# A change to a kernel

A Trainium2 kernel in Tile. Each change is traced through the code before it is run; then its result is given, and at the end why.

## The inputs

From the reference program:

~~~python
D_MODEL = 1024
BATCH = 1
SEQ = 1024
DEPTH = 1
N_MIXERS = 2
N_ATTN_LAYERS = (DEPTH + N_MIXERS - 1) // N_MIXERS
N_FOURIER_LAYERS = DEPTH // N_MIXERS
N_DIFF_HEADS = 8
DIFF_HEAD_DIM = D_MODEL // N_DIFF_HEADS // 2
DIFF_V_DIM = 2 * DIFF_HEAD_DIM
Q_BLOCK = 128
N_FOURIER_GROUPS = 4
FOURIER_GROUP_DIM = D_MODEL // N_FOURIER_GROUPS
N_EXPERT_GROUPS = 4
EXPERTS_PER_GROUP = 4
N_EXPERTS = N_EXPERT_GROUPS * EXPERTS_PER_GROUP
EXPERT_TOP_K = 2
D_EXPERT = D_MODEL // 2
N_ADA = 6
ADA_INIT_SCALE = 0.5
EPS = 1e-6
kernel_name = "hybrid_diffattn_fnet_hmoe_adaln"
_drawn_inputs = setup_inputs
def setup_inputs(seed: int = 0) -> dict:
    key = jax.random.key(seed)
    ks = jax.random.split(key, 24)
    D = D_MODEL
    def nrm(k, shape, scale):
        return jax.random.normal(k, shape, jnp.float32) * scale
    return {
        "x": nrm(ks[0], (BATCH, SEQ, D), 1.0),
        "c": nrm(ks[1], (BATCH, D), 1.0),
        "ada_w": nrm(ks[2], (DEPTH, D, N_ADA * D), ADA_INIT_SCALE * D ** -0.5),
        "ada_b": nrm(ks[3], (DEPTH, N_ADA * D), 0.02),
        "norm_mix": 1.0 + nrm(ks[4], (DEPTH, D), 0.02),
        "norm_ffn": 1.0 + nrm(ks[5], (DEPTH, D), 0.02),
        "attn_w_in": nrm(ks[6], (N_ATTN_LAYERS, D, 3 * D), D ** -0.5),
        "attn_lam_q1": nrm(ks[7], (N_ATTN_LAYERS, DIFF_HEAD_DIM), 0.1),
        "attn_lam_k1": nrm(ks[8], (N_ATTN_LAYERS, DIFF_HEAD_DIM), 0.1),
        "attn_lam_q2": nrm(ks[9], (N_ATTN_LAYERS, DIFF_HEAD_DIM), 0.1),
        "attn_lam_k2": nrm(ks[10], (N_ATTN_LAYERS, DIFF_HEAD_DIM), 0.1),
        "attn_subln": 1.0 + nrm(ks[11], (N_ATTN_LAYERS, DIFF_V_DIM), 0.02),
        "attn_w_out": nrm(ks[12], (N_ATTN_LAYERS, N_DIFF_HEADS * DIFF_V_DIM, D), (N_DIFF_HEADS * DIFF_V_DIM) ** -0.5),
        "fourier_w_in": nrm(ks[13], (N_FOURIER_LAYERS, D, D), D ** -0.5),
        "fourier_w_out": nrm(ks[14], (N_FOURIER_LAYERS, D, D), D ** -0.5),
        "router_group_w": nrm(ks[15], (DEPTH, D, N_EXPERT_GROUPS), D ** -0.5),
        "router_group_b": nrm(ks[16], (DEPTH, N_EXPERT_GROUPS), 0.01),
        "router_expert_w": nrm(ks[17], (DEPTH, D, N_EXPERT_GROUPS, EXPERTS_PER_GROUP), D ** -0.5),
        "router_expert_b": nrm(ks[18], (DEPTH, N_EXPERT_GROUPS, EXPERTS_PER_GROUP), 0.01),
        "expert_w_gate": nrm(ks[19], (DEPTH, N_EXPERTS, D, D_EXPERT), D ** -0.5),
        "expert_w_up": nrm(ks[20], (DEPTH, N_EXPERTS, D, D_EXPERT), D ** -0.5),
        "expert_w_down": nrm(ks[21], (DEPTH, N_EXPERTS, D_EXPERT, D), D_EXPERT ** -0.5),
        "norm_final": 1.0 + nrm(ks[22], (D,), 0.02),
    }
def setup_inputs(seed=0):
    import zlib
    import numpy as np
    out = dict(_drawn_inputs(seed))
    spreads = {}
    factors = {'norm_mix': 8.0,
     'norm_ffn': 5.288,
     'attn_lam_q1': 41.56,
     'attn_lam_k1': 60.744,
     'attn_lam_q2': 8.0,
     'attn_lam_k2': 8.0,
     'attn_subln': 7.882,
     'router_group_b': 8.0,
     'router_expert_b': 8.0,
     'norm_final': 8.038}
    for name, (base, spread) in spreads.items():
        noise = np.random.default_rng([zlib.crc32(name.encode()), seed]).standard_normal(out[name].shape)
        drawn = base * np.exp(spread * noise) if base else spread * noise
        out[name] = __import__('jax').numpy.asarray(drawn.astype(out[name].dtype))
    for name, factor in factors.items():
        out[name] = (out[name] * factor).astype(out[name].dtype)
    return out
~~~

## The kernel

This version passes the check below. Parts that the changes do not touch are left out, as marked.

~~~python
import concourse.bass as bass
import concourse.tile as tile
from concourse import mybir
F32 = mybir.dt.float32
F32R = mybir.dt.float32r
BF = mybir.dt.bfloat16
F16 = mybir.dt.float16
I32 = mybir.dt.int32
AF = mybir.ActivationFunctionType
OP = mybir.AluOpType
AX = mybir.AxisListType
PSUM = bass.MemoryType.PSUM
DRAM = bass.MemoryType.DRAM
P = 128
S = 1024
D = 1024
KT = D // P
TB = S // P
H = 8
DH = 64
G = 4
E = 4
NE = G * E
# ... lines 24 to 27 left out
def f(ap):
    return ap.bitcast(F32)
def build(tc, x, c, ada_w, ada_b, norm_mix, norm_ffn, w_in, lq1, lk1, lq2, lk2, subln, w_out,
# ... lines 31 to 34 left out
    ada_w = ada_w[0]
# ... lines 36 to 39 left out
    const = tc.alloc_tile_pool(name="const", bufs=1)
    dram = tc.alloc_tile_pool(name="dram", bufs=1, space=DRAM)
    od = dram.tile([H, P, S], F32, name="od")
# ... lines 43 to 55 left out
    hpool = tc.alloc_tile_pool(name="hT", bufs=1)
    hH = [hpool.tile([P, S], F32R, name="hH%d" % k) for k in range(KT)]
    hL = [hpool.tile([P, S], F32R, name="hL%d" % k) for k in range(KT)]
    wpool = tc.alloc_tile_pool(name="w", bufs=2)
    WB = 2
    negd_pool = tc.alloc_tile_pool(name="negd", bufs=1)
# ... lines 62 to 65 left out
    ps = tc.alloc_tile_pool(name="ps", bufs=1, space=PSUM)
    st = tc.alloc_tile_pool(name="start", bufs=1)
    def ps_s():
        return ps.tile([P, S], F32, name="S", bufs=2)
    def ps_mm():
        return ps.tile([P, 512], F32, name="mm", bufs=2)
    def ps_tp():
        return ps.tile([P, 4, P], F32, name="tp")
    def ps_av():
        return ps.tile([P, 512], F32, name="av")
    LD = 16
    def ld_tile():
        return st.tile([P, D], F32, name="ld", bufs=LD)
    crow = st.tile([8, P], F32, name="crow")
    nc.sync.dma_start(crow, c.rearrange("b (k p) -> (b k) p", p=P))
    xb = []
    for t in range(TB):
        xt = ld_tile()
        nc.sync.dma_start(xt, x[t * P:(t + 1) * P])
        xb.append(xt)
    rows = st.tile([32, P], F32, name="rows")
# ... lines 87 to 91 left out
    KQ = KT // NQ
    adv = ada_w[:, 0:2 * D].rearrange("(k p) (j n) -> p k j n", p=P, j=2)
# ... lines 94 to 101 left out
    Q, K, V = {}, {}, {}
    WS = {}
    def load_raw_w(h, m, raw=None):
        if raw is None:
            raw = wpool.tile([P, KT, P], F32, name="wraw", bufs=2)
# ... lines 107 to 109 left out
    def split_w(h, m, raw, pool=None, eng=nc.gpsimd):
        nb = 1 if pool else 2
        wh = (pool or wpool).tile([P, KT, P], F32R, name="wh", bufs=nb)
        wl = (pool or wpool).tile([P, KT, P], F32R, name="wl", bufs=nb)
        nc.scalar.copy(wh, raw)
        eng.tensor_tensor(wl, raw, f(wh), op=OP.subtract)
        WS[h, m] = (wh, wl)
# ... lines 117 to 121 left out
    idn = st.tile([P, P], F32, name="idn")
# ... lines 123 to 128 left out
    condc = const.tile([P, KT], F32, name="condc")
    cond = st.tile([P, KT], F32, name="cond")
# ... lines 131 to 134 left out
    xT = st.tile([P, KT, S], F32, name="xT")
    ss = st.tile([P, TB], F32, name="ss")
    rst = st.tile([P, TB], F32, name="rst")
    def square(t):
        nc.scalar.activation(ps_s(), xb[t], AF.Square, accum_out=ss[:, t:t + 1])
    def macc_step(qt, k):
        a = aw[qt, k]
        if k == 0:
            MA[qt] = st.tile([P, 2, QC], F32, name="macc", bufs=1)
            nc.vector.tensor_scalar(MA[qt], a, condc[:, 0:1], None, op0=OP.mult)
        else:
            nc.vector.scalar_tensor_tensor(MA[qt], a, condc[:, k:k + 1], MA[qt], op0=OP.mult, op1=OP.add)
    MA = {}
    pc = ps_av()
# ... lines 149 to 151 left out
    nc.scalar.activation(cond, cols[:, 0:8], AF.Exp, scale=-1.0)
    nc.vector.tensor_scalar(cond, cond, 1.0, None, op0=OP.add)
    nc.vector.reciprocal(cond, cond)
    nc.vector.tensor_tensor(condc, cond, cols[:, 0:8], op=OP.mult)
    nc.vector.scalar_tensor_tensor(negd, negd, -1.0, negd, op0=OP.mult, op1=OP.min)
    late = []
    for t in range(TB):
# ... lines 159 to 161 left out
        nc.scalar.activation(r, ss[:, t:t + 1], AF.Ln, scale=1.0 / D, bias=epst)
        nc.scalar.activation(r, r, AF.Exp, scale=-0.5)
        nc.gpsimd.tensor_scalar(xb[t], xb[t], r, 1.0, op0=OP.mult, op1=OP.mult)
        for kk in range(2):
            if t % 2 == 0:
                pt = ps_mm().rearrange("p (a b) -> p a b", b=P)
            else:
                pt = ps_tp() if kk == 0 else ps_av().rearrange("p (a b) -> p a b", b=P)
            for i in range(4):
                k = kk * 4 + i
                nc.tensor.transpose(pt[:, i], xb[t][:, k * P:(k + 1) * P], ident)
            dst = xT[:, kk * 4:kk * 4 + 4, t * P:(t + 1) * P]
            if t >= 6 and kk == 1:
                late.append((dst, pt))
            else:
                nc.vector.tensor_copy(dst, pt)
        if t == 3:
            pc = ps_av()
            nc.tensor.transpose(pc[:, 0:25], rows[0:25], ident[0:25, 0:25])
            nc.vector.tensor_copy(cols[:, 8:33], pc[:, 0:25])
    while late:
        nc.scalar.copy(*late.pop())
# ... lines 184 to 188 left out
    def mod_quarter(qt):
        pm = ps_av()
# ... lines 191 to 194 left out
        r = slice(qt * KQ, (qt + 1) * KQ)
        nc.vector.tensor_tensor(shcol[:, r], pm[:, 0:KQ], cols[:, 16 + qt * KQ:16 + (qt + 1) * KQ], op=OP.add)
        nc.vector.tensor_tensor(scol[:, r], pm[:, KQ:2 * KQ], cols[:, 24 + qt * KQ:24 + (qt + 1) * KQ], op=OP.add)
        nc.vector.scalar_tensor_tensor(scol[:, r], scol[:, r], 1.0, cols[:, 8 + qt * KQ:8 + (qt + 1) * KQ],
                                       op0=OP.add, op1=OP.mult)
        ks = range(qt * KQ, (qt + 1) * KQ)
        for k in ks:
            nc.scalar.activation(hH[k], xT[:, k], AF.Identity, scale=scol[:, k:k + 1], bias=shcol[:, k:k + 1])
            x2[k] = ld_tile()
            nc.gpsimd.tensor_scalar(x2[k], xT[:, k], scol[:, k:k + 1], shcol[:, k:k + 1],
                                    op0=OP.mult, op1=OP.add)
        for k in range(KT if qt + 1 < NQ else 0):
            macc_step(qt + 1, k)
        for k in ks:
            eng = nc.gpsimd if k < 2 * KQ + 1 else nc.vector
            eng.tensor_tensor(hL[k], x2[k], f(hH[k]), op=OP.subtract)
    def chain_mm(pq, h, m, ch, k):
        wh, wl = WS[h, m]
        n = slice(ch * 512, (ch + 1) * 512)
        for i, (w, t) in enumerate(((wh, hH), (wh, hL), (wl, hH))):
            nc.tensor.matmul(pq, w[:, k], t[k][:, n], start=(k == 0 and i == 0), stop=(k == KT - 1 and i == 2))
            yield
    def quarter_chains(qt, ms, at=None):
        for k in range(qt * KQ, (qt + 1) * KQ):
            if at and k == qt * KQ + 1:
                at()
            for i in range(3):
                for m, ch in ms:
                    wh, wl = WS[0, m]
                    w, t = ((wh, hH), (wl, hH), (wh, hL))[i]
                    nc.tensor.matmul(chains[m, ch], w[:, k], t[k][:, ch * 512:(ch + 1) * 512],
                                     start=(k == 0 and i == 0), stop=(k == KT - 1 and i == 2))
    kp, qp = ps_s(), ps_s()
    chains = {(1, 0): kp[:, 0:512], (1, 1): kp[:, 512:1024], (0, 0): qp[:, 0:512], (2, 0): ps_mm(), (2, 1): ps_mm()}
# ... lines 229 to 231 left out
    split_w(0, 2, wr[2], st, nc.vector)
# ... lines 233 to 240 left out
    lamv = st.tile([P, 4, DH], F32, name="lamv")
    for i, a in enumerate((lq1, lk1, lq2, lk2)):
        nc.sync.dma_start(lamv[:, i], bcast(a))
    lsum = st.tile([P, 2], F32, name="lsum")
    for i in range(2):
        lj = st.tile([P, DH], F32, name="lj")
        nc.vector.tensor_tensor(lj, lamv[:, 2 * i], lamv[:, 2 * i + 1], op=OP.mult)
        nc.vector.tensor_reduce(lsum[:, i:i + 1], lj, axis=AX.X, op=OP.add)
    nc.scalar.activation(lsum, lsum, AF.Exp)
    nc.vector.tensor_tensor(nlam, lsum[:, 1:2], lsum[:, 0:1], op=OP.subtract)
    nc.vector.tensor_scalar(nlam, nlam, LAM_INIT, None, op0=OP.subtract)
    zr = st.tile([P, 256], F32, name="zr")
# ... lines 253 to 256 left out
    st.release()
    at = tc.alloc_tile_pool(name="attn", bufs=1, reuse_waits="tile")
    at2 = tc.alloc_tile_pool(name="attn2", bufs=1, side="right", reuse_waits="tile")
    def evac_q(h, ch, pq):
        sc = DH ** -0.5 * 2.0 ** (h + 1)
        a = at.tile([P, 2, 512], F32R, name="Q", bufs=3)
        nc.scalar.activation(a[0:64, 0], pq[0:64], AF.Copy, scale=sc)
        nc.scalar.activation(a[64:128, 1], pq[64:128], AF.Copy, scale=sc)
        nc.vector.scalar_tensor_tensor(a[64:128, 0], pq[0:64], sc, f(a[0:64, 0]), op0=OP.mult, op1=OP.subtract)
        nc.vector.scalar_tensor_tensor(a[0:64, 1], pq[64:128], sc, f(a[64:128, 1]), op0=OP.mult, op1=OP.subtract)
        Q[h, ch] = a
    def evac_k(h, ch, pk):
        if ch == 0:
            K[h, 0] = at.tile([P, 3, S], F32R, name="K", bufs=2)
        b = K[h, ch] = K[h, 0]
        n = slice(ch * 512, (ch + 1) * 512)
        nc.scalar.copy(b[:, 0, n], pk)
        if h == 0:
            nc.scalar.copy(b[64:128, 1, n], pk[0:64])
            nc.scalar.copy(b[0:64, 2, n], pk[64:128])
        nc.vector.tensor_tensor(b[0:64, 1, n], pk[0:64], f(b[0:64, 0, n]), op=OP.subtract)
        nc.vector.tensor_tensor(b[64:128, 2, n], pk[64:128], f(b[64:128, 0, n]), op=OP.subtract)
        if h:
            nc.gpsimd.tensor_copy(b[64:128, 1, n], f(b[0:64, 0, n]))
            nc.gpsimd.tensor_copy(b[0:64, 2, n], f(b[64:128, 0, n]))
    def evac_v(h, ch, pv):
        vt = at2.tile([P, 512], F32, name="vt", tag="macc2") if (h, ch) == (H - 1, 1) else at.tile([P, 512], F32, name="vt")
# ... lines 284 to 293 stand in the diff
        V[h, ch] = v
# ... lines 295 to 301 stand in the diff
        yield
        load_split(h, 0)
        for ch in range(2):
            pq = yield from mm_gen(h, 1, ch)
            evac_k(h, ch, pq)
        pq = yield from mm_gen(h, 0, 0)
        evac_q(h, 0, pq)
        load_split(h, 2)
        pq = yield from mm_gen(h, 2, 0)
        vt = evac_v(h, 0, pq)
        pq = ps_mm()
        if h == H - 1:
            qq = ps_mm()
            for k in range(KT):
                yield from chain_mm(pq, h, 2, 1, k)
                yield from chain_mm(qq, h, 0, 1, k)
# ... lines 318 to 325 stand in the diff
            return
        for k in range(KT):
            if k == 4:
                yield from finish_v(h, 0, vt)
            yield from chain_mm(pq, h, 2, 1, k)
        vt = evac_v(h, 1, pq)
        pq = ps_mm()
        for k in range(KT):
            if k == 4:
                yield from finish_v(h, 1, vt)
            yield from chain_mm(pq, h, 0, 1, k)
# ... lines 337 to 342 stand in the diff
                next(fill_q[0][1])
                n -= 1
            except StopIteration:
                fill_q.pop(0)
    def until(d, key):
        while key not in d:
            fill(1)
    def qk(h, qb):
        ch, qo = divmod(qb, 4)
        until(K, (h, 1))
        until(Q, (h, ch))
        a = Q[h, ch]
        b = K[h, 1]
        q = slice(qo * P, (qo + 1) * P)
        slope = 2.0 ** -(h + 1)
        es, rs = [], []
        sps = [ps_s(), ps_s()]
        for m in range(2):
            for kc in range(2):
                n = slice(kc * 512, (kc + 1) * 512)
                nc.tensor.matmul(sps[m][:, n], a[:, m, q], b[:, 1 + m, n], start=True, stop=False)
        for kc in range(2):
            for m in range(2):
                n = slice(kc * 512, (kc + 1) * 512)
                r = slice(64 * m, 64 * m + 64)
                nc.tensor.matmul(sps[m][:, n], a[r, m, q], b[r, 0, n], start=False, stop=True)
        for m in range(2):
            e = at2.tile([P, S], F32, name="E", bufs=4)
            mn = at2.tile([P, 1], F32, name="mn", bufs=4)
            w0 = 896 - P * qb
            nc.vector.tensor_tensor_reduce(out=e, in0=sps[m], in1=negd[:, w0:w0 + S], op0=OP.add, op1=OP.min,
                                           scale=-slope, scalar=3.0e38, accum_out=mn)
            sm = at2.tile([P, 1], F32, name="sm", bufs=4)
            nc.scalar.activation(e, e, AF.Exp, bias=mn, scale=-1.0, accum_out=sm)
            r = at2.tile([P, 1], F32, name="r", bufs=4)
            nc.vector.reciprocal(r, sm)
# ... lines 379 to 385 stand in the diff
    AT = {}
    def tr(h, qb, a, kk):
        if qb % 2 == 0 and kk == 0:
            AT[h, qb // 2] = (at2.tile([P, KT, 256], F32R, name="aH", bufs=2),
                              at2.tile([P, KT, 256], F32R, name="aL", bufs=2))
        th, tl = AT[h, qb // 2]
        q = slice((qb % 2) * P, (qb % 2) * P + P)
        pt = ps_tp()
        for i in range(4):
            k = kk * 4 + i
            nc.tensor.transpose(pt[:, i], a[:, k * P:(k + 1) * P], ident)
        with tc.high_priority(offset=60):
            nc.scalar.copy(th[:, kk * 4:kk * 4 + 4, q], pt)
            nc.vector.tensor_tensor(tl[:, kk * 4:kk * 4 + 4, q], pt, f(th[:, kk * 4:kk * 4 + 4, q]), op=OP.subtract)
    def av(h, qp):
        until(V, (h, 0))
        until(V, (h, 1))
        th, tl = AT[h, qp]
        po = ps_av()
        o = po[:, 0:256]
        for k in range(KT):
            v = V[h, k // 4]
            vk = slice((k % 4) * P, (k % 4) * P + P)
            nc.tensor.matmul(o, v[:, 0, vk], th[:, k], start=(k == 0), stop=False)
            nc.tensor.matmul(o, v[:, 0, vk], tl[:, k], start=False, stop=False)
            nc.tensor.matmul(o, v[:, 1, vk], th[:, k], start=False, stop=(k == KT - 1))
# ... lines 412 to 417 stand in the diff
        nc.tensor.matmul(ms, onesm, sq, start=True, stop=True)
        nc.scalar.activation(sq, ms, AF.Ln, bias=epst)
# ... lines 420 to 444 stand in the diff
            nc.sync.dma_start(modd[j // 2:j // 2 + 1, (j % 2) * 512:(j % 2) * 512 + 512], bb)
    A = {}
    q1 = ps_av()
    for k in range(KT):
        for _ in chain_mm(q1, 0, 0, 1, k):
            pass
    evac_k(0, 0, chains[1, 0])
    evac_k(0, 1, chains[1, 1])
    evac_q(0, 0, chains[0, 0])
    gens = {1: qkv_gen(1)}
    next(gens[1])
    v0 = [evac_v(0, ch, chains[2, ch]) for ch in range(2)]
    A[0, 0] = qk(0, 0)
    for ch in range(2):
        for _ in finish_v(0, ch, v0[ch]):
            pass
    evac_q(0, 1, q1)
    start_order.__exit__(None, None, None)
    tc.no_sync_barrier()
    def post_consts():
        cst = at.tile([P, 3, D], F32, name="K", bufs=2)
        g1b, sh2b, s2b = (cst[:, i] for i in range(3))
        nfb = at.tile([P, D], F32, name="V", bufs=4)
        nc.sync.dma_start(g1b, bcast(modd[0:1]))
# ... lines 469 to 490 stand in the diff
        for i, h in enumerate(range(H)[hs]):
            WR[h] = raw[:, i]
    def split_wo(h):
        for i, n in enumerate(("hH%d", "hL%d")):
            WO[i].append(hpool.tile([P, D], F32R, name="wo", tag=n % h))
        if h in WRAW:
            load_wo(slice(h, h + 1), wpool.tile([P, 1, D], F32, name="wraw", bufs=2))
        if h == H - 1:
            for i in range(2):
                r = slice(i * 512, (i + 1) * 512)
                a = at2.tile([P, 512], F32, name="aw2", bufs=2)
                nc.sync.dma_start(a, w_out[:, h, r])
                nc.scalar.copy(WO[0][h][:, r], a)
# ... lines 504 to 528 stand in the diff
            for h in hs:
                for s, (w, wt) in enumerate(((oH, WO[0]), (oH, WO[1]), (oL, WO[0]))):
                    nc.tensor.matmul(py, w[:, h], wt[h][:, ns], start=(h == 0 and s == 0), stop=(h == H - 1 and s == 2))
                    yield
        def chunk(t, n, py=None):
            ns = slice(n * 512, (n + 1) * 512)
            if py is None:
                py = ps_mm()
                yield from sums(t, n, py, range(H))
            a, xt, sq, rst = st[t][2:6]
            nc.vector.tensor_tensor(a[:, ns], py, g1b[:, ns], op=OP.mult)
            nc.vector.tensor_tensor(xt[:, ns], xt[:, ns], a[:, ns], op=OP.add)
            nc.vector.tensor_tensor(a[:, ns], xt[:, ns], s2b[:, ns], op=OP.mult)
            nc.scalar.activation(py, xt[:, ns], AF.Square, accum_out=sq[:, n:n + 1])
            if n == 0:
                nc.scalar.activation(sq[:, 0:1], sq[:, 0:1], AF.Identity, scale=1.0 / D, bias=epst)
            else:
                nc.scalar.activation(rst, sq[:, 1:2], AF.Ln, scale=1.0 / D, bias=sq[:, 0:1])
                nc.scalar.activation(rst, rst, AF.Exp, scale=-0.5)
                nc.sync.dma_start(accd[t * P:(t + 1) * P], xt)
        def trans(t, kk, pt=None):
            a = st[t][2]
            if kk == 0:
# ... lines 552 to 563 stand in the diff
            nc.sync.dma_start(h2d[t * P:(t + 1) * P], a)
        def router(t, ks, pl):
# ... lines 566 to 607 stand in the diff
        write_h2(t - 1)
        c1 = chunk(t, 1)
        for _ in range(12):
            next(c1)
        yield from trans(t, 0, ps_s()[:, 0:512].rearrange("p (a b) -> p a b", b=P))
        yield from router(t - 1, range(KT), pl_tp())
        for _ in c1:
            yield
        pl = ps_s()[:, 0:20]
        yield from router(t, range(4), pl)
        yield from trans(t, 1)
        yield from router(t, range(4, KT), pl)
        a = st[t][2]
        nc.scalar.activation(a, a, AF.Copy, scale=st[t][5])
        nc.gpsimd.tensor_tensor(a, a, sh2b, op=OP.add)
        nc.sync.dma_start(h2d[t * P:(t + 1) * P], a)
        last_order.__exit__(None, None, None)
    wr20 = negd_pool.tile([P, KT, 20], F32, name="wr20")
    nc.sync.dma_start(wr20[:, :, 0:4], rgw[0].rearrange("(k p) g -> p k g", p=P))
    nc.sync.dma_start(wr20[:, :, 4:20], rew[0].rearrange("(k p) g e -> p k (g e)", p=P))
    br20 = negd_pool.tile([P, 20], F32, name="br20")
    nc.sync.dma_start(br20[:, 0:4], bcast(rgb))
# ... lines 630 to 660 stand in the diff
    NP = 12
    NSLOT = 14
    HP = 100
    NRAW = 12
    NRAW1 = 8
    NEARLY = 3
    CNT = 62
    XPH = (74, 86)
    SMM = 80
    OH = 40
    NARM = 2
    GAT = 198
# ... lines 673 to 675 left out
    def raw_tile():
        pool, nb = (mwr, NRAW1) if nrt[0] % NRAW < NRAW1 else (mw, NRAW - NRAW1)
        nrt[0] += 1
        return pool.tile([P, 1024], F32, name="wraw", bufs=nb)
    def load_raw(e, i):
        raw = raw_tile()
        if i < 8:
            src = (wg if i % 2 == 0 else wu)[0, e].rearrange("(k p) n -> p k n", p=P)
            hf, kk = i // 4, (i // 2) % 2
            nc.sync.dma_start(raw.rearrange("p (k n) -> p k n", k=4),
                              src[:, kk * 4:kk * 4 + 4, hf * 256:hf * 256 + 256])
# ... lines 687 to 694 left out
    def slots_to(n):
        while nheld[0] < n:
            WP[divmod(nheld[0], NP)] = slot_tiles()
            nheld[0] += 1
    def split_hi(e, i):
        slots_to(e * NP + i + 1)
        nc.scalar.copy(WP[e, i][0], RAW[e, i])
    def split_lo(e, i, eng=None):
        high, low = WP[e, i]
        eng = eng or (nc.gpsimd if i in PLO else nc.vector)
        eng.tensor_tensor(low, RAW[e, i], f(high), op=OP.subtract)
# ... lines 706 to 709 left out
    def raw_to(n):
        while nraw[0] < min(n, NE * NP):
            load_raw(*divmod(nraw[0], NP))
            nraw[0] += 1
    def split_to(n):
        while nsplit[0] < min(n, NE * NP):
            split_piece(*divmod(nsplit[0], NP))
            split_done(1)
    def split_done(n):
        nsplit[0] += n
        raw_to(nsplit[0] + NRAW)
    PLO = (8, 11)
    EVAC = 52
    N0 = 20
    SPL = [(0, split_hi, 4), (0, split_lo, 4), (0, split_hi, 5), (0, split_lo, 5), (2, split_hi, 6), (3, split_hi, 7),
           (30, split_lo, 6), (48, split_hi, 8), (48, split_lo, 8), (50, split_lo, 7), (50, split_hi, 10), (50, split_lo, 10),
           (69, split_hi, 9), (70, split_lo, 9), (72, split_hi, 11), (80, split_lo, 11)]
    now[0] = 64
    fill(6)
# ... lines 729 to 734 stand in the diff
    for i in range(NEARLY):
        split_hi(0, i)
        split_lo(0, i, nc.gpsimd)
    nsplit[0] = NEARLY
    fill(1 << 30)
    at.release()
    ps.release()
    negd_pool.release()
    wpool.release()
    hpool.release()
    mp = tc.alloc_tile_pool(name="moe", bufs=1, reuse_waits="tile")
    mps = tc.alloc_tile_pool(name="moep", bufs=1, space=PSUM, reuse_waits="tile")
# ... lines 747 to 814 left out
    oG = next(fm)
    ge = rtile("ge", TB, 4)
    v.tensor_tensor(ge, gl, gmax[:, :, None].to_broadcast([P, TB, 4]), op=OP.subtract)
    nc.scalar.activation(ge, ge, AF.Exp)
    next(fm)
    next(fm)
# ... lines 821 to 824 left out
    es = rtile("es", TB, E)
    v.tensor_reduce(es, t16.rearrange("p t g e -> p t e g"), axis=AX.X, op=OP.add)
    v.tensor_reduce(gw, ge, axis=AX.X, op=OP.add)
    fm = first_max("o1", es, m1)
    o1 = next(fm)
    v.reciprocal(gw, gw)
    next(fm)
    next(fm)
    lim = rtile("lim", TB, E)
    v.tensor_scalar(lim, o1, 0.5, -3.0e38, op0=OP.subtract, op1=OP.mult)
    v.tensor_tensor(es, es, lim, op=OP.min)
    fm = first_max("o2", es, m2)
    o2 = next(fm)
    v.tensor_tensor(d2, m2, m1, op=OP.subtract)
    nc.scalar.activation(d2, d2, AF.Exp)
    next(fm)
    v.memset(ob, 1.0)
    next(fm)
    t4 = rtile("t4", TB, E)
    v.tensor_tensor(t4, o1, o2, op=OP.add)
    v.tensor_scalar(w1, d2, 1.0, None, op0=OP.add)
# ... lines 846 to 857 left out
    v.scalar_tensor_tensor(pos1, ppos, 1.0, mkb, op0=OP.add, op1=OP.mult)
# ... lines 859 to 864 left out
    def gate_parts():
# ... lines 866 to 868 left out
        v.tensor_tensor(ew, ew, t4, op=OP.add)
        v.tensor_tensor(gates, oGb, ew[:, :, None, :].to_broadcast([P, TB, G, E]), op=OP.mult)
        for i in range(3):
            v.tensor_copy(aux[:, :, :, 3 + i], gr)
            if i < 2:
                v.tensor_tensor(gr, gr, aux[:, :, :, 3 + i], op=OP.subtract)
    def slots(e, nb, base=None):
# ... lines 876 to 878 left out
        else:
            oh = mp.tile([P, TB, n], BF, name="ohl", tag="hs")
# ... lines 881 to 883 left out
        else:
            for t in range(TB):
                v.tensor_scalar(oh[:, t, :n], io1[:, :n], base, pos1[:, t, e:e + 1], op0=OP.add, op1=OP.is_equal)
        return oh
    def slots_mm(e, nb, oh):
# ... lines 889 to 895 left out
        if nb == 2:
            g.memset(ax[M2:, 1], 0.0)
            nc.scalar.copy(ax[:M2, 1], pi[:M2, 1])
        nc.scalar.copy(ax[:, 0], pi[:, 0])
        tt = mp.tile([P, 2, 4], F32, name="tt", bufs=4)
        idx = mp.tile([P, 2], I32, name="ix", bufs=4)
        g.tensor_scalar(tt[:, :nb, 0], ax[:, :nb, 2], njn, pj, op0=OP.mult, op1=OP.add)
        g.tensor_tensor(tt[:, :nb, 1], ax[:, :nb, 0], ax[:, :nb, 1], op=OP.add)
        g.tensor_tensor(tt[:, :nb, 2], tt[:, :nb, 0], tt[:, :nb, 1], op=OP.add)
        g.tensor_copy(idx[:, :nb], tt[:, :nb, 2])
        g.tensor_tensor(tt[:, :nb, 2], ax[:, :nb, 3], ax[:, :nb, 4], op=OP.add)
        g.tensor_tensor(tt[:, :nb, 3], tt[:, :nb, 2], ax[:, :nb, 5], op=OP.add)
# ... lines 908 to 915 left out
    def xpose(xg, XT=None):
        if XT is None:
            XT = mp.tile([P, 2, KT, P], F32R, name="XT", bufs=2)
        for kk in range(2):
            pt = mps.tile([P, 4, P], F32, name="xt", bufs=2)
            for i in range(4):
                k = kk * 4 + i
                nc.tensor.transpose(pt[:, i], xg[:, k * P:(k + 1) * P], ident)
                yield
            r = slice(kk * 4, kk * 4 + 4)
            with tc.high_priority(offset=HP):
                nc.scalar.copy(XT[:, 0, r], pt)
                v.tensor_tensor(XT[:, 1, r], pt, f(XT[:, 0, r]), op=OP.subtract)
        return XT
    def small_pe(xg):
        pt = mps.tile([P, KT, M2], F32, name="xt", bufs=2)
        for k in range(KT):
            nc.tensor.transpose(pt[:, k], xg[:M2, k * P:(k + 1) * P], ident[:M2, :M2])
        return pt
    def small_evac(pt, XT):
        for k in range(0, KT, 4):
            nc.scalar.copy(XT[:, 0, k:k + 4, 0:M2], pt[:, k:k + 4])
            v.tensor_tensor(XT[:, 0, k:k + 4, M2:], pt[:, k:k + 4], f(XT[:, 0, k:k + 4, 0:M2]), op=OP.subtract)
    def run(g):
        try:
            while True:
                next(g)
# ... lines 943 to 945 left out
    nfin, jk, XC = ([None] for _ in range(3))
# ... lines 947 to 953 left out
    def rstd_of(ss, R=P):
        nc.gpsimd.tensor_scalar(ss[:, 0:1], ss[:, 0:1], 1.0 / D, EPS, op0=OP.mult, op1=OP.add)
# ... lines 956 to 961 left out
    def rstds(i, j):
        nc.gpsimd.tensor_scalar(SS[:, 0, i:j], SS[:, 0, i:j], 1.0 / D, EPS, op0=OP.mult, op1=OP.add)
        nc.gpsimd.tensor_tensor(SS[:, 1, i:j], SS[:, 0, i:j], mhalf.to_broadcast([P, j - i]), op=OP.pow)
    def finish15(ix, py, yo, xc):
        sq = ss_tile()
        for i in range(2):
            h = slice(i * 512, (i + 1) * 512)
            v.tensor_tensor(yo[:, h], py[i], g2b[:, h], op=OP.mult)
            v.tensor_tensor(xc[:, h], xc[:, h], yo[:, h], op=OP.add)
            nc.scalar.activation(py[i], xc[:, h], AF.Square, accum_out=sq[:, i:i + 1])
            if i == 0:
                nc.scalar.activation(sq[:, 0:1], sq[:, 0:1], AF.Identity, scale=1.0 / D, bias=epst)
        v.tensor_tensor(yo, xc, nfin[0], op=OP.mult)
        r = sq[:, 1:2]
        nc.scalar.activation(r, r, AF.Ln, scale=1.0 / D, bias=sq[:, 0:1])
        nc.scalar.activation(r, r, AF.Exp, scale=-0.5)
        nc.scalar.activation(yo[:, 0:512], yo[:, 0:512], AF.Copy, scale=r)
# ... lines 979 to 1001 left out
    def gate(pg, g, R, lo=None):
        sl = mp.tile([P, 256], F32, name="sl")
        if R == M2:
            lo = lo[:R].rearrange("p (i n) -> p i n", i=2)
            nc.scalar.copy(lo, pg[R:])
            v.tensor_tensor(lo, lo, pg[:R], op=OP.add)
# ... lines 1008 to 1011 left out
    def hid(sl, R, name="hid", bufs=2):
        ph = mps.tile([P, 2, P], F32, name="tp")
# ... lines 1014 to 1017 left out
        nc.scalar.copy(hi, ph[:, :, :R])
        v.tensor_tensor(lo, ph[:, :, :R], f(hi), op=OP.subtract)
        return hT
    def down(e, py, hf, hT, R, ns=(0, 1)):
        terms = [(i, xi, wi) for i in range(2) for xi, wi in TERMS[R]]
        terms.sort(key=lambda t: t[1])
        for n in ns:
            for j, (i, xi, wi) in enumerate(terms):
                yield
                nc.tensor.matmul(py[n], hT[:, xi, i], WP[e, 8 + hf * 2 + i][wi][:, n * 512:(n + 1) * 512],
                                 start=(hf == 0 and j == 0), stop=(hf == 1 and j == len(terms) - 1), skip_group_check=True)
    def take(g, n):
        for _ in range(n):
            next(g, None)
    def fold(py, yo, n):
        r = slice(n * 512, (n + 1) * 512)
        nc.scalar.copy(yo[:M2, r], py[n][M2:])
        v.tensor_tensor(yo[:M2, r], yo[:M2, r], py[n][:M2], op=OP.add)
    def scatter_add(ix, yo):
        nc.gpsimd.indirect_dma_start(out=accd, out_offset=bass.IndirectOffsetOnAxis(ap=ix, axis=0),
                                     in_=yo, in_offset=None, compute_op=OP.add)
# ... lines 1039 to 1042 left out
    def over_finish(e, ix, R, xc, yo):
        if e < NE - 1:
            scatter_add(ix[:R], yo[:R])
        if e >= NE - 2:
            xc, yo = xc[:R], yo[:R]
            v.tensor_tensor(xc, xc, yo, op=OP.add)
# ... lines 1049 to 1053 left out
    def over_block(e, XT, ix, g, R, lo=None):
# ... lines 1055 to 1057 left out
        py = [mps.tile([P, 512], F32, name="py%d" % n, tag="xt", bufs=2) for n in range(2)]
        for hf in range(2):
            sl = gate(run(gu(e, XT, hf, R, ("gu", "idx")[hf])), g, R, lo[:, hf * 512:(hf + 1) * 512] if R == M2 else None)
            run(down(e, py, hf, hid(sl, R, "hs", 1), R))
        for n in range(2):
            r = slice(n * 512, (n + 1) * 512)
            if R == M2:
                fold(py, yo, n)
                v.tensor_tensor(yo[:R, r], yo[:R, r], g2b[:R, r], op=OP.mult)
            else:
                v.tensor_tensor(yo[:, r], py[n], g2b[:, r], op=OP.mult)
        over_finish(e, ix, R, xc, yo)
    def over_loop(e, XT, n):
        tc.no_sync_barrier()
        with tc.If(n > P + M2):
            v.memset(bs, float(P + M2))
            with tc.For_i(P + M2, n, P):
# ... lines 1075 to 1078 left out
                v.tensor_scalar(bs, bs, float(P), None, op0=OP.add)
    def block(e, XT, idx, tt, hooks):
        count = [0]
        ix = idx[:, 0:1]
        last = e == NE - 1
        hooks = sorted(hooks, key=lambda hk: hk[0])
        py = [mps.tile([P, 512], F32, name="py%d" % i) for i in range(2)]
        def upto(c):
            while hooks and hooks[0][0] <= c:
                hooks.pop(0)[1]()
        def go(g, n=1 << 30):
            try:
                for _ in range(n):
                    next(g)
# ... lines 1093 to 1101 left out
        if last:
            s1 = gate(pg1, tt[:, 0, 3:4], P)
            go(down(e, py, 0, h0, P))
# ... lines 1105 to 1107 left out
            run(down(e, py, 1, h1, P))
            finish15(ix, py, mp.tile([P, D], F32, name="yo"), XC[0])
# ... lines 1110 to 1112 left out
        nx = [divmod(j, NP) for j in range(nsplit[0], nsplit[0] + (0 if last else NARM))]
# ... lines 1114 to 1119 left out
        with tc.If(n > P) as arm:
            pt = small_pe(XG[e, 1])
            g = tt[:, 1, 3:4]
            xs = XG[e, 1]
            if last:
                small_evac(pt, XT)
                over_block(e, XT, idx[:, 1:2], g, M2, xs)
            else:
                oyo = mp.tile([P, D], F32, name="yo") if e < NE - 2 else xs
                s1 = gate(pg1, tt[:, 0, 3:4], P)
                small_evac(pt, XT)
                d = down(e, py, 0, h0, P)
# ... lines 1132 to 1139 left out
                u0 = hid(t0, M2, "hs", 1)
                t1 = gate(run(g1), g, M2, xs[:, 512:1024])
                d = down(e, py, 1, h1, P)
                run(down(e, spy, 0, u0, M2))
                take(d, 4)
                u1 = hid(t1, M2, "hs", 1)
# ... lines 1146 to 1154 left out
        if last:
            return
        with arm.Else():
            s1 = gate(pg1, tt[:, 0, 3:4], P)
            d = down(e, py, 0, h0, P)
# ... lines 1160 to 1163 left out
            run(down(e, py, 1, h1, P))
# ... lines 1165 to 1170 left out
        def evac():
            yo = mp.tile([P, D], F32, name="yo")
            v.tensor_tensor(yo[:, 0:512], py[0], g2b[:, 0:512], op=OP.mult)
# ... lines 1174 to 1197 left out
    XG = {(0, 0): gather(ns[0][0], 0, "xa"), (0, 1): gather(ns[0][0], 1, "xb")}
# ... lines 1199 to 1204 left out
    XT = run(xpose(XG[0, 0]))
# ... lines 1206 to 1210 left out
    for e in range(NE):
# ... lines 1212 to 1245 left out
        if e + 1 < NE:
# ... lines 1247 to 1249 left out
            XT = xp[0]
# ... lines 1251 to 1261 left out
def kernel(**inputs):
# ... lines 1263 to 1267 left out
    for name in _INS:
        a = np.ascontiguousarray(inputs[name])
        arrays["in_" + name] = a
        args.append(nc.dram_tensor("in_" + name, a.shape, mybir.dt.from_np(a.dtype), kind="ExternalInput").ap())
# ... lines 1272 to 1276 left out
~~~

## The check

Each version is built for the chip and then run in the instruction-level simulator with its race detector on. The run must end, and the outputs must be finite and agree with the reference within bounds. A version can fail by a data race, a semaphore race, a deadlock, NaN or inf, wrong values, a read of memory that it has not written, or a refusal by the build. The simulator fills memory that was never written with NaN and refuses most reads of bytes that still belong to an earlier tile. Tile gives a tile its slot at its first write; tiles of one tag take their slots in the order in which the code first writes them, while other ready work may be reordered; a deadlock over slots is found when the kernel is built.

## Change 1, to the kernel above

~~~diff
--- before.py
+++ after.py
@@ -284,10 +284,12 @@
         nc.scalar.copy(vt, pv)
         return vt
     def finish_v(h, ch, vt):
-        pt = ps_mm()
+        end = (h, ch) == (H - 1, 1)
+        pt = ps_tp().rearrange("p a b -> p (a b)") if end else ps_mm()
         for i in range(4):
             nc.tensor.transpose(pt[:, i * P:(i + 1) * P], vt[:, i * P:(i + 1) * P], ident)
-            yield
+            if not end:
+                yield
         v = at.tile([P, 2, 512], F32R, name="V", bufs=4)
         nc.scalar.copy(v[:, 0], pt)
         nc.vector.tensor_tensor(v[:, 1], pt, f(v[:, 0]), op=OP.subtract)
@@ -295,7 +297,9 @@
     def mm_gen(h, m, ch):
         pq = ps_mm()
         for k in range(KT):
+            free[0] = k in FK
             yield from chain_mm(pq, h, m, ch, k)
+        free[0] = False
         return pq
     def qkv_gen(h):
         load_split(h, 1)
@@ -318,8 +322,9 @@
                 split_wo(k)
                 if k == 1:
                     load_wo(slice(2, 5), at.tile([P, 3, D], F32, name="K", bufs=2))
-            vt = [vt, evac_v(h, 1, pq)]
-            evac_q(h, 1, qq)
+            with tc.high_priority(offset=EVP):
+                vt = [vt, evac_v(h, 1, pq)]
+                evac_q(h, 1, qq)
             yield
             for ch in range(2):
                 yield from finish_v(h, ch, vt[ch])
@@ -337,6 +342,12 @@
         evac_q(h, 1, pq)
     fill_q = []
     now = [0]
+    NF, LO, HI = (4, 51, 58)
+    F1 = 4
+    FK = (3, 4, 5)
+    EVP = 60
+    GT = 0
+    PS = range(0)
     def fill(n):
         while n > 0 and fill_q and fill_q[0][0] <= now[0]:
             try:
@@ -379,7 +390,10 @@
             es.append(e)
             rs.append(r)
         r2 = at2.tile([P, 1], F32, name="r2", bufs=4)
-        nc.scalar.activation(es[0], es[0], AF.Copy, scale=rs[0])
+        if h * 8 + qb in PS:
+            nc.gpsimd.tensor_scalar(es[0], es[0], rs[0], 1.0, op0=OP.mult, op1=OP.mult)
+        else:
+            nc.scalar.activation(es[0], es[0], AF.Copy, scale=rs[0])
         nc.vector.tensor_tensor(r2, rs[1], nlam, op=OP.mult)
         nc.vector.scalar_tensor_tensor(es[0], es[1], r2, es[0], op0=OP.mult, op1=OP.add)
         return es[0]
@@ -412,6 +426,7 @@
         sq = at2.tile([P, 256], F32, name="sq", bufs=2)
         nc.scalar.activation(sq, o, AF.Square)
         return h, qp, po, sq
+    ON = []
     def av_norm(h, qp, po, sq):
         o = po[:, 0:256]
         ms = po[:, 256:512]
@@ -420,25 +435,31 @@
         nc.scalar.activation(sq, sq, AF.Exp, scale=-0.5)
         on = at2.tile([P, 256], F32, name="on", bufs=2)
         nc.vector.scalar_tensor_tensor(on, o, gcol, sq, op0=OP.mult, op1=OP.mult)
-        nc.sync.dma_start(od[h, :, qp * 256:(qp + 1) * 256], on)
+        if (h, qp) == (H - 1, 0):
+            ON.append(on)
+        else:
+            nc.sync.dma_start(od[h, :, qp * 256:(qp + 1) * 256], on)
+    free, ready = [False], [False]
     def mod_gen():
         for j in range(8):
             c0 = 2 * D + j * 512
             acc = at2.tile([P, 512], F32, name="macc2")
             aws = []
             for k in range(KT):
-                a = at2.tile([P, 512], F32, name="aw2", bufs=2)
-                nc.sync.dma_start(a, ada_w[k * P:(k + 1) * P, c0:c0 + 512])
+                while len(aws) < min(k + 2, KT):
+                    a = at2.tile([P, 512], F32, name="aw2", bufs=2)
+                    nc.sync.dma_start(a, ada_w[len(aws) * P:(len(aws) + 1) * P, c0:c0 + 512])
+                    aws.append(a)
                 if k == 0:
-                    nc.vector.tensor_scalar(acc, a, condc[:, 0:1], None, op0=OP.mult)
+                    nc.vector.tensor_scalar(acc, aws[k], condc[:, 0:1], None, op0=OP.mult)
                 else:
-                    nc.vector.scalar_tensor_tensor(acc, a, condc[:, k:k + 1], acc, op0=OP.mult, op1=OP.add)
+                    nc.vector.scalar_tensor_tensor(acc, aws[k], condc[:, k:k + 1], acc, op0=OP.mult, op1=OP.add)
                 last = now[0]
-                yield
-            while now[0] == last:
+                ready[0] = k == KT - 1
                 yield
             bb = at2.tile([1, 512], F32, name="bb", tag="aw2", bufs=2)
             nc.sync.dma_start(bb, ada_b[:, c0:c0 + 512])
+            ready[0] = False
             pr = ps_mm()
             nc.tensor.matmul(pr, ones, acc, start=True, stop=True)
             nc.vector.tensor_tensor(bb, pr[0:1], bb, op=OP.add)
@@ -469,22 +490,25 @@
         nc.sync.dma_start(sh2b, bcast(modd[1:2]))
         nc.sync.dma_start(s2b, bcast(modd[2:3]))
         nc.sync.dma_start(nfb, bcast(norm_ffn))
-        nc.vector.scalar_tensor_tensor(s2b, s2b, 1.0, nfb, op0=OP.add, op1=OP.mult)
-        return g1b, sh2b, s2b
-    def router_bias():
         shc = at2.tile([P, KT], F32, name="shc", tag="sq", bufs=2)
         nc.sync.dma_start(shc, modd[1:2].rearrange("b (k p) -> p (b k)", p=P))
+        return g1b, sh2b, s2b, nfb, shc
+    def router_bias(shc):
         sw = at2.tile([P, KT, 20], F32, name="sw", tag="on", bufs=2)
         nc.vector.tensor_tensor(sw, wr20, shc[:, :, None].to_broadcast([P, KT, 20]), op=OP.mult)
+        for _ in range(BW):
+            yield
         pb = ps_tp().rearrange("p a b -> p (a b)")[:, 0:20]
         for k in range(KT):
             nc.tensor.matmul(pb, ones, sw[:, k], start=(k == 0), stop=(k == KT - 1))
+        nc.vector.tensor_tensor(br20, br20, pb, op=OP.add)
         yield
-        nc.vector.tensor_tensor(br20, br20, pb, op=OP.add)
     WO = ([], [])
-    OE = nc.gpsimd
+    BW = 1
     WRAW = (0, 1, 5, 6)
-    WLE = [nc.gpsimd] * H
+    WLD = ()
+    OLD = (0,)
+    WT = 3
     WR = {}
     def load_wo(hs, raw):
         nc.sync.dma_start(raw, w_out[:, hs])
@@ -504,25 +528,28 @@
                 nc.gpsimd.tensor_tensor(WO[1][h][:, r], a, f(WO[0][h][:, r]), op=OP.subtract)
             return
         nc.scalar.copy(WO[0][h], WR[h])
-        WLE[h].tensor_tensor(WO[1][h], WR[h], f(WO[0][h]), op=OP.subtract)
-    def post_gen(cst):
-        g1b, sh2b, s2b = cst
+        (nc.vector if h in WLD else nc.gpsimd).tensor_tensor(WO[1][h], WR[h], f(WO[0][h]), op=OP.subtract)
+    def post_gen():
         st = {}
         def load(t, part=2):
             tk = slice(t * P, (t + 1) * P)
             odt = od.rearrange("h p t -> p h t")[:, :, tk]
-            if part != 1:
-                st[t] = [wpool.tile([P, H, P], F32R, name=n, bufs=2) for n in ("wh", "wl")]
-                st[t, 0] = wpool.tile([P, H, P], F32, name="wraw", bufs=2)
-            hs = (slice(0, H - 1), slice(H - 1, H), slice(0, H))[part]
-            orw = st[t, 0][:, hs]
+            if part == 1:
+                on = ON[0][:, t * P:(t + 1) * P]
+                oH, oL = (o[:, H - 1] for o in st[t][:2])
+                nc.scalar.copy(oH, on)
+                nc.vector.tensor_tensor(oL, on, f(oH), op=OP.subtract)
+                return
+            st[t] = [wpool.tile([P, H, P], F32R, name=n, bufs=2) for n in ("wh", "wl")]
+            hs = slice(0, H if part else H - 1)
+            orw = wpool.tile([P, H, P], F32, name="wraw", bufs=2)[:, hs]
             oH, oL = (o[:, hs] for o in st[t][:2])
             nc.sync.dma_start(orw, odt[:, hs])
             nc.scalar.copy(oH, orw)
-            OE.tensor_tensor(oL, orw, f(oH), op=OP.subtract)
-        def wait_for(t):
-            while now[0] < 7 * 8 + 2 * (t // 2) + 4 and now[0] < 64:
-                yield
+            (nc.vector if t in OLD else nc.gpsimd).tensor_tensor(oL, orw, f(oH), op=OP.subtract)
+        load(0, 0)
+        load(1, 0)
+        g1b, sh2b, s2b, nfb, shc = post_consts()
         def sums(t, n, py, hs):
             oH, oL = st[t][:2]
             ns = slice(n * 512, (n + 1) * 512)
@@ -552,12 +579,13 @@
                 st[t].append(at.tile([P, KT, P], F32, name="Q", bufs=3))
             h2T = st[t][6]
             if pt is None:
-                pt = ps_tp() if kk == 0 else ps_av().rearrange("p (a b) -> p a b", b=P)
+                pt = ps_tp() if kk == 0 or now[0] < 65 else ps_av().rearrange("p (a b) -> p a b", b=P)
             for i in range(4):
                 k = kk * 4 + i
                 nc.tensor.transpose(pt[:, i], a[:, k * P:(k + 1) * P], ident)
+            nc.scalar.copy(h2T[:, kk * 4:kk * 4 + 4], pt)
+            for i in range(4):
                 yield
-            nc.scalar.copy(h2T[:, kk * 4:kk * 4 + 4], pt)
         def write_h2(t):
             a, rst = st[t][2], st[t][5]
             nc.vector.scalar_tensor_tensor(a, a, rst, sh2b, op0=OP.mult, op1=OP.add)
@@ -566,42 +594,53 @@
             h2T = st[t][6]
             for k in ks:
                 nc.tensor.matmul(pl, h2T[:, k], wr20[:, k], start=(k == 0), stop=(k == KT - 1))
-                yield
             if k == KT - 1:
                 nc.vector.scalar_tensor_tensor(L[:, t], pl, st[t][5], br20, op0=OP.mult, op1=OP.add)
+            for k in ks:
+                yield
         def pl_tp():
             return ps_tp().rearrange("p a b -> p (a b)")[:, 0:20]
-        load(0, 0)
-        load(1, 0)
+        def load_next(t):
+            if t < TB and t not in st and now[0] >= min(7 * 8 + 2 * (t // 2) + 4, 64):
+                load(t)
+        def first():
+            py = [ps_mm(), ps_mm()]
+            yield from sums(0, 0, py[0], range(H - 1))
+            nc.vector.scalar_tensor_tensor(s2b, s2b, 1.0, nfb, op0=OP.add, op1=OP.mult)
+            yield from router_bias(shc)
+            yield from sums(0, 1, py[1], range(H - 1))
+            while not ON:
+                yield
+            load(0, 1)
+            load(1, 1)
+            for n in range(2):
+                yield from sums(0, n, py[n], (H - 1,))
+                yield from chunk(0, n, py[n])
+        def block(t):
+            if t == 0:
+                yield from first()
+                return
+            yield from chunk(t, 0)
+            yield from trans(t - 1, 0)
+            yield from trans(t - 1, 1)
+            if t < TB - 1:
+                yield from chunk(t, 1)
+                yield from router(t - 1, range(KT), pl_tp())
+                write_h2(t - 1)
         for t in range(TB):
-            if 0 < t < TB - 1:
-                yield from wait_for(t + 1)
-                load(t + 1)
+            while t not in st:
+                load_next(t)
+                if t not in st:
+                    yield
             tg, nb = ("V", 4) if t % 2 else ("Q", 3)
             xt = at.tile([P, D], F32, name="xt", tag="V", bufs=4)
             nc.sync.dma_start(xt, x[t * P:(t + 1) * P])
             st[t] += [at.tile([P, D], F32, name="hrow", tag=tg, bufs=nb), xt,
                       const.tile([P, 2], F32, name="s2", bufs=2), const.tile([P, 1], F32, name="r2", bufs=2)]
-            if t == 0:
-                py = [ps_mm(), ps_mm()]
-                for n in range(2):
-                    yield from sums(t, n, py[n], range(H - 1))
-                    if n == 0:
-                        yield from router_bias()
-                yield from wait_for(1)
-                load(0, 1)
-                load(1, 1)
-                for n in range(2):
-                    yield from sums(t, n, py[n], (H - 1,))
-                    yield from chunk(t, n, py[n])
-            else:
-                yield from chunk(t, 0)
-                yield from trans(t - 1, 0)
-                yield from trans(t - 1, 1)
-                if t < TB - 1:
-                    yield from chunk(t, 1)
-                    yield from router(t - 1, range(KT), pl_tp())
-                    write_h2(t - 1)
+            for _ in block(t):
+                if t:
+                    load_next(t + 1)
+                yield
         t = TB - 1
         last_order = tc.manual_schedule(engines={mybir.EngineType.Activation, mybir.EngineType.DVE})
         last_order.__enter__()
@@ -630,31 +669,39 @@
     nc.sync.dma_start(br20[:, 4:20], bcast(reb.rearrange("b g e -> b (g e)")))
     seq = [(h, qb) for h in range(H) for qb in range(8)]
     for h in range(1, H):
-        fill_q.append(((h - 1) * 8 + (h > 1), gens.get(h) or qkv_gen(h)))
+        fill_q.append(((h - 1) * 8 + (GT if h > 1 else 0), gens.get(h) or qkv_gen(h)))
     mods = mod_gen()
+    MR = (2,)
     pend = None
     norm_pend = None
+    def pieces(n):
+        for _ in range(n):
+            fill(1)
+            if ready[0] and free[0]:
+                next(mods, None)
     for i, (h, qb) in enumerate(seq):
         now[0] = i
         if h == H - 1 and qb == 0:
-            fill_q.append((7 * 8, post_gen(post_consts())))
+            fill_q.append((7 * 8, post_gen()))
         if i + 1 < len(seq):
             A[seq[i + 1]] = qk(*seq[i + 1])
-        fill(4)
+        steps = MR[i % len(MR)] if i >= 2 else 0
+        n = NF if LO <= i < HI else 5
+        pieces(F1 if n == 5 else n)
         tr(h, qb, A[h, qb], 0)
         if norm_pend:
             av_norm(*norm_pend)
             norm_pend = None
-        fill(5)
+        pieces(n)
         if pend:
             norm_pend = av(*pend)
             pend = None
-        fill(5)
+        pieces(n)
         tr(h, qb, A[h, qb], 1)
-        fill(5)
-        if i >= 2:
-            for _ in range(2 if i % 2 == 0 else 1):
-                next(mods, None)
+        pieces(n)
+        while steps and not ready[0]:
+            steps -= 1
+            next(mods, None)
         if qb % 2 == 1:
             pend = (h, qb // 2)
     WP = {}
@@ -729,6 +776,7 @@
     norm_pend = av(*pend)
     fill(12)
     av_norm(*norm_pend)
+    now[0] = 65
     at2.release()
     mwr = tc.alloc_tile_pool(name="moewr", bufs=1, side="right", reuse_waits="tile")
     raw_to(NRAW1)
~~~

### Trace

1. Hunks, in order.
- `finish_v`: head 7's second half moves its transposes from tag "mm" to "tp" and loses its yields.
- `mm_gen` sets `free[0]`. The h=7 evacuations go under `high_priority(offset=EVP)`.
- New constants. `qk` gains a gpsimd arm chosen by `PS`.
- `av_norm` keeps `on` of (7,0) in `ON` instead of storing it to `od`.
- `mod_gen` prefetches one "aw2" tile and uses `ready` in place of the `now` test.
- `post_consts` and `router_bias`: `shc` loads earlier (tag "sq"); the `s2b` and `br20` updates move.
- `post_gen`: part 1 of `load` reads `ON`; `load_next`, `first` and `block` replace `wait_for`; `trans` and `router` yield after their work.
- Main loop: `pieces`, and generators gated by `GT`. Later, `now[0] = 65`.

2. New names. `qk(0, 0)` runs in the start section and reads `PS`, which is set beside `fill_q` earlier in `build`. `range(0)` is empty, so the ScalarE copy stays. `next(gens[1])` stops at the first yield, before `mm_gen`; `free` is assigned before `mod_gen` is defined, so it exists when `mm_gen` runs. `EVP` and `FK` are set earlier still. `WT` is unused. The `block` inside `post_gen` is local and does not disturb the expert `block`.

3. Can `mod_gen` take an "mm" slot (bufs=2) that is not coming free? `pr = ps_mm()` is reached only from `if ready[0] and free[0]`, since the step loop has `while steps and not ready[0]`. `free[0]` is true only inside `mm_gen` at k=3..5, where one `pq` is open. The other slot's last tile already has its reader issued: `evac_k`, `evac_q`, `evac_v`, or the previous head's `evac_q(h, 1, pq)`, which runs before its StopIteration. The two-tile stretches (v1 with `finish_v`, the second `q` chain with `finish_v`, head 7's `pq` and `qq`) come after `free[0] = False`. `pr` therefore waits only on issued work.

4. Does `modd` get finished before `post_consts` reads it? A qkv generator gives 1 + 4·24 + 28 + 28 = 153 pieces; an iteration gives 4+5+5+5 = 19. Free windows are about pieces 11-19, 35-43, 59-67 and 83-91, that is, relative iterations 0 to 4.
- j=0 needs 8 steps at two each for i=2..5, so it is ready at the end of i=5. Iterations 5-7 have no window; it finishes at i=8, and that call also does k=0 of j=1.
- Seven further steps take i=8..11. The window at i=12 (pieces 77-95) finishes j=1; then i=16, 20, 24, 28, 32, and j=7 at about 36.
- The lag grows by about a piece per head, to roughly five, and window 83-91 still meets relative iteration 4.
- `post_gen` cannot start before 56, so all rows are written. After exhaustion `next(mods, None)` returns and `steps` counts down.

5. "aw2", bufs=2. At k=0 a0 and a1 load; at k=1 a2 is issued after a0's reader; at k=7 nothing new loads. `bb` takes a6's slot, whose reader is already issued. Two live tiles never exceed two slots. Head 7's `split_wo` use comes after the last j.

6. When does `post_gen` start? Head 7 gives 97 + 48 + 1 + 4 = 150 pieces: three iterations of 19 from 48, then 16 each for 51..57. It ends about i=56 or 57. `finish_v(7, 1)` runs in the call that ends the generator, so V[7,1] precedes `nfb` in tag "V". Its "tp" tile is written and read with no yield between. `tr`, `trans`, `router` and `router_bias` likewise finish with "tp" before yielding, so no "tp" tile is held open across another's use.

7. Does `load(0, 0)` read od that is unwritten? It takes heads 0..6, tokens 0..127, and `load(1, 0)` tokens 128..255; both are qp 0. `av_norm` for (6,0) ran at i=51. Head 7 is excluded by `slice(0, H if part else H-1)`.

8. `ON`. (7,0) is pended at 57, `av` at 58, `av_norm` at 59. `first` takes 21 + 2 + 21 = 44 pieces, so `while not ON` is reached about i=59; `load(0, 1)` and `load(1, 1)` then read both 128-column halves of the 256-wide tile. Tag "on" has two slots: `sw` (about i=58) releases after the `pb` matmuls, one yield later; on(7,1) at 61 takes that slot; on(7,2) at 63 takes the slot of (7,0), whose readers were issued about i=60. No cycle. Is od[7, :, 0:256] read later? Part 2 loads start at t=2, token 256, so no.

9. `load_next` gates. t=2,3 open at 62, and (7,1) is normed at 61. t=4,5 open at 64, after (7,2) at 63. t=6,7 open at min(66, 64) = 64, but (7,3) is normed only after `fill(6)` and `fill(12)`. Can those 18 pieces reach `load(6)`? It needs block 5 running. Through i=63 there are about 16 + 6·19 = 130 pieces; block 0 takes about 50 and block 1 takes 24+8+24+8 = 64, so block 2 is running. Eighteen more stay in block 2, where only `load_next(3)` is possible. This gap closes by count with a wide margin.

10. "wh"/"wl" reuse, bufs=2. `load(2)` in block 1 takes t=0's slots, and all of `sums(0, ...)` is issued by then; `load(t + 1)` in block t follows `sums(t - 1, 1)`. The sizes of `st[t]` hold: two entries from `load`, then four, then `h2T` at index 6.

11. Tags "V" and "Q". `nfb` and xt0 take head 6's slots; xt1 takes `nfb`'s, freed by the `s2b` update inside `first`; hrow1 takes xt0's after its `accd` store. In "Q", hrow0 takes the third slot, h2T0 that of Q[7,0], whose last `qk` is issued at i=58, and hrow2 (about i=63) that of Q[7,1], issued through i=62, or hrow0's. "sq": `shc` holds one slot until `sw`, about i=58, and the other slot serves `av`.

12. PSUM. The two `py` groups in `first` are separate one-bank "mm" tiles and stay open across other work. The Trainium skill's PSUM page says a starting matmul clears bits over its own bank only, so "tp" work leaves them alone. `start` is only at h=0, s=0, and the (H-1,) call continues the sum.

13. Order of values. `s2b` is updated before `chunk(0, ...)`, and `br20` before the first `router`. `router` issues all its ks and then the L write; in the tail, `trans(t, 1)` still precedes `router(t, range(4, KT))`. `trans` avoids "av" while `now[0] < 65`, and 65 is set after the last `av_norm`. The at2 tiles are all used before `at2.release()`.

14. Weighing. No fault found. The riskiest new access is `load(0, 1)` reading `ON[0]` across a two-slot tag; `while not ON` and the counts in step 8 close it. The remaining risk is in slot pressure and scheduling that the left-out lines could affect. The forecast is a pass.

Verdict before the run: it passes the check (chance of passing: 83 in 100).

### Result

The version passed the check.

## Why change 1 passed

A near version deadlocked:

~~~text
DeadlockException: Deadlock detected!
Tile tp_6253 (needed by I-6254, InstMatmult from kernel.py::410) is waiting for a slot of tag 'tp' (without tag= or offset=, a tile's tag is its name) of pool 'ps' (bufs=1); all of that tag's slots are held by tp_6251.
Tile xt_6417 (needed by I-6418, InstDMACopy from kernel.py::635) is waiting for a slot of tag 'V' of pool 'attn' (bufs=4); all of that tag's slots are held by V_5863, V_5871, hrow_6118, xt_6116.
If the tiles on a line above must be live at the same time, raise bufs= for their tag or give some of them another tag.
  line 1318, in kernel: with tile.TileContext(nc) as tc:
~~~

From that version to this one:

~~~diff
--- before.py
+++ after.py
@@ -502,6 +502,6 @@
         for k in range(KT):
             nc.tensor.matmul(pb, ones, sw[:, k], start=(k == 0), stop=(k == KT - 1))
+        nc.vector.tensor_tensor(br20, br20, pb, op=OP.add)
         yield
-        nc.vector.tensor_tensor(br20, br20, pb, op=OP.add)
     WO = ([], [])
     BW = 1
@@ -580,10 +580,11 @@
             h2T = st[t][6]
             if pt is None:
-                pt = ps_tp() if kk == 0 else ps_av().rearrange("p (a b) -> p a b", b=P)
+                pt = ps_tp() if kk == 0 or now[0] < 65 else ps_av().rearrange("p (a b) -> p a b", b=P)
             for i in range(4):
                 k = kk * 4 + i
                 nc.tensor.transpose(pt[:, i], a[:, k * P:(k + 1) * P], ident)
+            nc.scalar.copy(h2T[:, kk * 4:kk * 4 + 4], pt)
+            for i in range(4):
                 yield
-            nc.scalar.copy(h2T[:, kk * 4:kk * 4 + 4], pt)
         def write_h2(t):
             a, rst = st[t][2], st[t][5]
@@ -594,7 +595,8 @@
             for k in ks:
                 nc.tensor.matmul(pl, h2T[:, k], wr20[:, k], start=(k == 0), stop=(k == KT - 1))
-                yield
             if k == KT - 1:
                 nc.vector.scalar_tensor_tensor(L[:, t], pl, st[t][5], br20, op0=OP.mult, op1=OP.add)
+            for k in ks:
+                yield
         def pl_tp():
             return ps_tp().rearrange("p a b -> p (a b)")[:, 0:20]
@@ -775,4 +777,5 @@
     fill(12)
     av_norm(*norm_pend)
+    now[0] = 65
     at2.release()
     mwr = tc.alloc_tile_pool(name="moewr", bufs=1, side="right", reuse_waits="tile")
~~~

The fragile resource is tag "tp", one slot in pool `ps`, shared from the main loop on by `tr`, `trans`, `router`, `router_bias` and the last `finish_v`. `pieces` can stop `post_gen` at any yield, and `tr` may be coded next. PE keeps its written order here (`pe_order`), so a "tp" tile must have its last PE instruction coded before a yield at which `tr` is coded next. Here `nc.scalar.copy(h2T[...], pt)` precedes the yields in `trans`, the `L[:, t]` write precedes them in `router`, and the `br20` add precedes the last yield of `router_bias`.

The near version yielded after each transpose in `trans` and each matmul in `router`. Its message has I-6254 (line 410, which by the diff's shift is the transpose in `tr`) needing tp_6253 while tp_6251 is held. The ids leave room for one instruction between the tiles. That fits `trans` or `router` stopped after its first operation, likely `trans` for token block 0; `router_bias` would have coded eight matmuls. xt_6417 is a likely consequence: `hrow_6118` and `xt_6116`, apparently block 1's, cannot be released while block 1 is stuck. The rule comes from the message and the code: on an engine that issues in written order, as PE does here under `pe_order`, a one-slot tile still awaiting a later instruction of that engine must not be followed there by a write to another tile of its tag. The printed message does not spell out the whole cycle. It arose in the build, so nothing reached a chip.

The trace in hindsight. The forecast was right. Step 6 decided it: "finish with "tp" before yielding" is exactly what the near version lacked. The recounts agree: 153 pieces per generator, 19 per iteration, `mod_gen` finishing rows at i=8, 12 and on to 36, 150 pieces for head 7, 44 in `first`, and 130 pieces against 50 + 64 before block 2. Step 14 named `ON[0]` as the riskiest access, but the near version shows that "tp" was the narrower place. The pass settles for the build the slot doubts of steps 3, 8 and 11, and step 14's reserve about left-out lines.

To carry over. When generators that share a one-slot PSUM tag are interleaved with other code using that tag, on an engine that issues in written order, check that each tile's last instruction on that engine is coded before any yield at which the other user can run.
